# A change to a kernel

A Trainium2 kernel in raw Bass. Each change is traced through the code before it is run; then its result is given, and at the end why.

## The inputs

From the reference program:

~~~python
D_MODEL = 1024
BATCH = 1
SEQ = 256
DEPTH = 1
CHUNK = 64
CONV_CH = D_MODEL
CONV_K = 31
D_INNER = 2 * D_MODEL
HEAD_DIM = 64
N_HEADS = D_INNER // HEAD_DIM
N_GROUPS = 8
HEADS_PER_GROUP = N_HEADS // N_GROUPS
D_STATE = 128
SSM_CONV_K = 4
XBC_CH = D_INNER + 2 * N_GROUPS * D_STATE
FFN_HIDDEN = ((8 * D_MODEL // 3 + 255) // 256) * 256
RMS_EPS = 1e-6
LN_EPS = 1e-5
OFF_Z = 2 * CONV_CH
OFF_XBC = OFF_Z + D_INNER
OFF_DT = OFF_XBC + XBC_CH
OFF_GATE = OFF_DT + N_HEADS
IN_COLS = OFF_GATE + 2 * D_MODEL
LRU_HEADS = 16
LRU_HEAD_DIM = 64
D_LRU = LRU_HEADS * LRU_HEAD_DIM
SC_GROUPS = 8
SC_GROUP_DIM = 64
D_SC = SC_GROUPS * SC_GROUP_DIM
D_MIX = D_LRU + D_SC
D_IN = 2 * D_LRU + 3 * D_SC
LRU_CONV_WIDTH = 4
SC_CONV_WIDTH = 3
RG_C = 8.0
D_FF = 3 * D_MODEL
FFN_CONV_WIDTH = 3
EPS = 1e-6
_drawn_inputs = setup_inputs
def setup_inputs(seed=0):
    out = dict(first_inputs(seed))
    for name, value in second_inputs(seed + 1).items():
        if name != "x":
            out[name + "_2"] = value
    return out
def setup_inputs(seed=0):
    import zlib
    import numpy as np
    out = dict(_drawn_inputs(seed))
    spreads = {}
    factors = {'gate_b': 8.0,
     'glu_b': 4.783,
     'conv_ln_b': 5.726,
     'conv_pw_b': 3.452,
     'ssm_conv_b': 2.689,
     'norm1_g_2': 5.926,
     'lru_conv_b_2': 27.568,
     'lru_ba_2': 64.0,
     'lru_bx_2': 64.0,
     'norm2_g_2': 46.376,
     'final_g_2': 7.493}
    for name, (base, spread) in spreads.items():
        noise = np.random.default_rng([zlib.crc32(name.encode()), seed]).standard_normal(out[name].shape)
        drawn = base * np.exp(spread * noise) if base else spread * noise
        out[name] = jnp.asarray(drawn.astype(out[name].dtype))
    for name, factor in factors.items():
        out[name] = (out[name] * factor).astype(out[name].dtype)
    return out
~~~

## The kernel

This version passes the check below. Parts that the changes do not touch are left out, as marked.

~~~python
from contextlib import ExitStack
import numpy as np
import concourse.bass as bass
from concourse import mybir
F32 = mybir.dt.float32
F32R = mybir.dt.float32r
ALU = mybir.AluOpType
ACT = mybir.ActivationFunctionType
P = 128
T = 256
D = 1024
KD = D // P
TT = T // P
PIECE = 8 * P
RING = 8
LEAD = 6
# ... lines 17 to 21 left out
GROUPS = 8
HEADS = 32
HPG = HEADS // GROUPS
HD = 64
D_INNER = 2 * D
SSM_K = 4
# ... lines 28 to 36 left out
FFN_K = 3
# ... lines 38 to 40 left out
GLU0 = 0
SSM0 = GLU0 + 2 * KD
TURN0 = SSM0 + 6
EARLY = 3
LOOP0 = TURN0 + 6 + EARLY
GATES0 = LOOP0 + 8 * (GROUPS - 2)
# ... lines 47 to 56 left out
LRUG0 = SC0 + 3 * KSC
OUT2 = LRUG0 + KD
UP2 = OUT2 + KD + KSC
DOWN2 = UP2 + 2 * KF2
# ... lines 61 to 66 stand in the diff
PARAMS = [("mix_pre_g", KD), ("glu_b", 2 * KD), ("conv_dw_w", KD * CONV_K), ("conv_dw_b", KD),
          ("conv_ln_g", KD), ("conv_ln_b", KD), ("conv_pw_b", KD), ("ssm_conv_w", 32 * SSM_K),
          ("ssm_conv_b", 32), ("d_skip", 16), ("ssm_norm_g", 16), ("gate_b", 2 * KD), ("mix_post_g", KD),
          ("ffn_pre_g", KD), ("ffn_post_g", KD), ("norm1_g_2", KD), ("lru_conv_w_2", KD * LRU_K),
# ... lines 71 to 73 left out
AT = {}
# ... lines 75 to 79 left out
def stream_order():
    packed = (0, 1, 3, 4, 6, 7), (2, 5)
    loop = TURN0 + 6
    last = loop + 8 * (GROUPS - 2)
    gate = [last + n for n in range(2 * KD + 2) if n not in packed[1]]
    order = list(range(TURN0 + 6 + EARLY))
    for s in range(6):
        order[TURN0 + TURN_IN[s]] = TURN0 + s
    for n in range(EARLY):
        order[TURN0 + TURN_GATE[n]] = gate[n]
    for i in range(GROUPS - 2):
        turn = dict(zip(IN_AT + OUT_AT, packed[0] + packed[1]))
        order += [loop + 8 * i + turn[n] for n in range(8)]
    rest = gate[EARLY:]
    order += [last + packed[1][OUT_AT.index(n)] if n in OUT_AT else rest.pop(0) for n in range(TAIL0 - GATES0)]
    order += range(TAIL0, PIECES)
    assert sorted(order) == list(range(PIECES))
    return order
def drained_by(g, s):
    if isinstance(g, int) and g < 2:
# ... lines 100 to 106 stand in the diff
        self.sem, self.n, self.turn = sem, 0, None
    def value(self):
        return self.n if self.turn is None else self.n + self.per * self.turn
    def up(self, instruction):
        instruction.then_inc(self.sem, 1)
        self.n += 1
        return self.value()
    def enter(self, turn, per):
        self.turn, self.per, self.start = turn, per, self.n
    def leave(self, turns):
        assert self.n - self.start == self.per, (self.n - self.start, self.per)
        self.n, self.turn = self.start + self.per * turns, None
def hybrid_kernel(nc, x_in, weights, params_in, w_dt, lru_w, consts, out):
    cs_dram = nc.dram_tensor("cs_dram", [HEADS + HPG, T], F32).ap()
    stack = ExitStack()
    with stack:
        def sb(name, shape, dt=F32, scope=stack):
            return scope.enter_context(nc.sbuf_tensor(name, shape, dt))
        def sem(name):
            return stack.enter_context(nc.semaphore(name))
        raw = sb("raw", [P, RING, PIECE])
        w_hi = sb("w_hi", [P, RING, PIECE], F32R)
        w_lo = sb("w_lo", [P, RING, PIECE], F32R)
        x = sb("x", [P, KD, T])
        h = sb("h", [P, KD, 2 * T], F32R)
        h_lo, h_hi = h[:, :, 0:T], h[:, :, T:2 * T]
        par = sb("par", [P, NPAR])
        cst = sb("cst", [P, 5 * P])
        half = sb("half", [P, TT])
# ... lines 136 to 139 left out
        scale = sb("scale", [P, TT])
# ... lines 141 to 158 left out
        gates = sb("gates", [P, 2 * KD, T], scope=s3)
        ubuf = sb("ubuf", [P, 4, SSM_K - 1 + T], scope=s3)
        gb = sb("gb", [P, 4, T], scope=s3)
        zs = sb("zs", [P, 2, T], scope=s3)
# ... lines 163 to 166 left out
        y = sb("y", [P, 2, T], scope=s3)
        ysq = sb("ysq", [P, 2, T], scope=s3)
        yn = sb("yn", [P, 2, T], scope=s3)
        mixed = sb("mixed", [P, KD, T], scope=s3)
        hf = mixed
        part = sb("part", [P, 2, T], scope=s3)
        wdt = sb("wdt", [P, KD, HEADS], scope=s3)
        tok = sb("tok", [P, 5, HEADS], scope=s3)
        stack_of = sb("stack_of", [P, HEADS], scope=s3)
        dt_parts = ysq[:, 0, :]
        ysum = sb("ysum", [P, TT], scope=s3)
        s3.close()
        s4 = ExitStack()
        hid = sb("hid", [P, KF2, 2 * T], F32R, s4)
        hid_lo, hid_hi = hid[:, :, 0:T], hid[:, :, T:2 * T]
        stage3 = sb("stage3", [P, 2, T], scope=s4)
        s4.close()
        s5 = ExitStack()
        ig = sb("ig", [P, KD, T], scope=s5)
        a_t = sb("a_t", [P, KD, T], scope=s5)
        th = sb("th", [P, KD, T], scope=s5)
        bd = sb("bd", [P, KD, 2, P], scope=s5)
        sc = sb("sc", [P, KSC, T], scope=s5)
        lru = sb("lru", [P, KD, T], scope=s5)
# ... lines 191 to 203 left out
        A = [stack.enter_context(nc.psum_tensor(f"A{i}", [P, 512], F32)) for i in range(4)]
# ... lines 205 to 240 left out
        loaded = [sem(f"loaded{i}") for i in range(RING)]
        x_loaded = [sem(f"x_loaded{quarter}") for quarter in range(4)]
        const_loaded, wdt_loaded = sem("const_loaded"), sem("wdt_loaded")
        gain_loaded, gained, first_scaled = sem("gain_loaded"), sem("gained"), sem("first_scaled")
# ... lines 245 to 250 stand in the diff
        staged, stage_hi, operand_ready = sem("staged"), sem("stage_hi"), sem("operand_ready")
        act_steps, dve_steps, pool_steps = sem("act_steps"), sem("dve_steps"), sem("pool_steps")
        dt_raw_ready, dt_raw_used, cs_ready, tok_psum, scale_read = (
# ... lines 254 to 258 left out
        gate_ready, pairs_drained, drained = sem("gate_ready"), sem("pairs_drained"), sem("drained")
# ... lines 260 to 282 left out
        def col(name, c, n=1):
            return par[:, AT[name] + c:AT[name] + c + n]
# ... lines 285 to 288 left out
        def _(sp_):
            def load_x(quarter):
                ks = slice(quarter * 2, quarter * 2 + 2)
                sp_.dma_start(x[:, ks, :], x_in[:, ks, :]).then_inc(x_loaded[quarter], 16)
            def load_first_piece(half_w, landed):
                at = slice(half_w * PIECE // 2, (half_w + 1) * PIECE // 2)
                sp_.dma_start(raw[:, 0, at], weights[0, :, 0, at]).then_inc(landed, 16)
            load_x(0)
            load_first_piece(0, first_half)
            load_x(1)
            load_x(2)
            load_first_piece(1, loaded[0])
            load_x(3)
            sp_.dma_start(cst[:, 0:2 * P], consts[:, 0:2 * P]).then_inc(const_loaded, 16)
            for p, src in enumerate(stream_order()):
                if p == 0:
                    assert src == 0
                    continue
                s = p % RING
# ... lines 308 to 313 stand in the diff
                if p == 1:
                    sp_.dma_start(wdt[:, :, :], w_dt).then_inc(wdt_loaded, 16)
                    sp_.dma_start(cst[:, 2 * P:], consts[:, 2 * P:]).then_inc(mask_loaded, 16)
                    sp_.dma_start(par[:, EARLY_PAR:], params_in[:, EARLY_PAR:]).then_inc(par_loaded, 16)
            for c in range(0, DVE_OUT, 2):
                sp_.wait_ge(out_ready, c // 2 + 1)
                sp_.dma_start(out[:, c:c + 2, :], m_wide[:, c:c + 2, :]).then_inc(stored, 16)
            sp_.wait_ge(stored, 16 * (DVE_OUT // 2 + KD - DVE_OUT))
        @block.gpsimd
        def _(pool):
# ... lines 324 to 326 left out
            nc.gpsimd.memset(ubuf[:, :, 0:SSM_K - 1], 0.0).then_inc(constants_written, 1)
            nc.gpsimd.memset(gates[0:HEADS, 8, :], 1.0).then_inc(constants_written, 1)
            pool.wait_ge(constants_written, 5)
            def rsqrt(n):
                pool.wait_ge(mean_ready, n)
                nc.gpsimd.tensor_tensor(scale[:, :], moment[:, :], half[:, :], ALU.pow).then_inc(scale_ready, 1)
            rsqrt(1)
            pool.wait_ge(const_loaded, 16)
            nc.gpsimd.tensor_tensor(stack_of[:, :], ident[:, 0:HEADS], ident[:, HEADS:2 * HEADS], ALU.add).then_inc(pool_steps, 1)
            for q in range(2, 4):
# ... lines 337 to 343 stand in the diff
                pool.wait_ge(weighted, c + 1)
                nc.gpsimd.tensor_tensor(m_wide[:, c, :], m_wide[:, c, :], rs, ALU.mult).then_inc(pool_out, 1)
        @block.tensor
        def _(pe):
            mm = nc.tensor.matmul
            def tile(slot, j, hi, lo, dst, first, last, free=False):
                wh = w_hi[:, slot, j * P:(j + 1) * P]
                wl = w_lo[:, slot, j * P:(j + 1) * P]
                mm(dst, wh, lo, start=first, stop=False, skip_group_check=free)
                mm(dst, wh, hi, start=False, stop=False, skip_group_check=free)
                return mm(dst, wl, hi, start=False, stop=last, skip_group_check=free)
            def native_loaded(p, turn=0):
                pe.wait_ge(loaded[p % RING], 16 * (p // RING + 1) + 16 * turn)
            def native_piece(p, dst, operand, ready=None):
                native_loaded(p)
                for k in range(KD):
                    if ready is not None:
                        pe.wait_ge(ready, k + 1)
# ... lines 362 to 368 stand in the diff
                    ins = tile(p % RING, k, hi[:, k, :], lo[:, k, :], dst, k == 0, k == KD - 1)
                ins.then_inc(pieces_done, 1)
            def wide_piece(p, turn, bank):
                pe.wait_ge(lo_ready, split_order(p, turn))
                for k in range(KD):
                    mm(bank, w_hi[:, p % RING, k * P:(k + 1) * P], h[:, k, :], start=k == 0, stop=False,
                       skip_group_check=True)
                    ins = mm(bank[:, 0:T], w_lo[:, p % RING, k * P:(k + 1) * P], h_hi[:, k, :], start=False,
                             stop=k == KD - 1, skip_group_check=True)
                ins.then_inc(pieces_done, 1)
# ... lines 379 to 381 left out
            def two_pieces(p, bank0, bank1, hi, lo, ready, n):
                pe.wait_ge(lo_ready, split_order(p + 1))
                for k in range(KD):
                    pe.wait_ge(ready, n + k + 1)
                    for j, bank in enumerate((bank0, bank1)):
                        ins = tile((p + j) % RING, k, hi[:, k, :], lo[:, k, :], bank, k == 0, k == KD - 1)
                        if k == KD - 1:
                            ins.then_inc(pieces_done, 1)
# ... lines 390 to 404 left out
            def scaled_four(p, operand, summed_n, norm_n, banks, norm_bank):
                pe.wait_ge(lo_ready, split_order(p + 3))
                for k in range(KD):
                    at = slice(k * P, (k + 1) * P)
                    pe.wait_ge(stage_hi, operand + k + 1)
# ... lines 410 to 413 left out
                    for j in range(4):
                        ins = mm(banks[j], w_hi[:, (p + j) % RING, at], h_lo[:, k, :], start=False, stop=k == KD - 1)
                        if k == KD - 1:
                            ins.then_inc(pieces_done, 1)
# ... lines 418 to 444 left out
            ins.then_inc(pieces_done, 1)
# ... lines 446 to 454 left out
            ins.then_inc(pieces_done, 1)
# ... lines 456 to 460 left out
            for c in range(1, KD):
                for j in range(2):
                    if c >= 2:
                        pe.wait_ge(pairs_drained, c - 1)
                    p, dst = GLU0 + 2 * c + j, A[2 * (c % 2) + j][:, 0:T]
# ... lines 466 to 469 left out
                    if p == GLU0 + 5:
                        pe.wait_ge(stack_ready, 1)
                        pe.wait_ge(dt_scaled, 1)
                        mm(B[0:HEADS, 1, 0:T], stack_of[:, :], dt_parts, start=True, stop=True).then_inc(dt_raw_ready, 1)
            def step_transposes():
# ... lines 475 to 477 left out
                for n, src in enumerate([dtw[0:HEADS, 0, 0:P], dtw[0:HEADS, 0, P:T], dtw[0:HEADS, 1, 0:P],
                                         dtw[0:HEADS, 1, P:T], dtw[0:HEADS, 2, 0:P]]):
                    ins = nc.tensor.transpose(A[3][:, n * HEADS:(n + 1) * HEADS], src, ident[0:HEADS, 0:HEADS])
                ins.then_inc(tok_psum, 1)
            def ring_bank(o):
                return A[o % 3][:, 0:T]
            def single(p, o, turn=0, g=0):
                if o >= 3:
                    pe.wait_ge(drained, o - 2 + 6 * g)
                else:
                    pe.wait_ge(pairs_drained, KD - 1 if o < 2 else KD)
                chunk_piece(p, turn, ring_bank(o), h_hi, h_lo)
            for o in range(6):
                single(SSM0 + o, o)
                if o == 1:
                    step_transposes()
                    pe.wait_ge(dt_raw_used, 1)
                    pe.wait_ge(constants_written, 4)
                    clear_accumulators()
            def cb(g):
                pe.wait_ge(silu_ready, 4 * g + 2)
                pe.wait_ge(scale_read, g + 1)
                mm(A[3][:, 0:T], gb[:, 0, 0:P], gb[:, 1, :], start=True, stop=True)
                mm(A[3][:, T:T + P], gb[:, 0, P:T], gb[:, 1, P:T], start=True, stop=True).then_inc(cb_ready, 1)
# ... lines 502 to 509 left out
            def y_products(g):
                pe.wait_ge(m_ready, g + 1)
                for r in range(HPG):
                    rows = slice(HD * (r % 2), HD * (r % 2) + HD)
                    at = (r // 2) * T
# ... lines 515 to 526 left out
            def out_piece(p, turn, g, c, between=None):
# ... lines 528 to 534 left out
                ins.then_inc(pieces_done, 1)
            chain = {1: cb, 2: x_transposes, 3: y_products, 5: y_scale}
            def group_turn(g, base, t):
                for s in range(6):
                    single(base + IN_AT[s], 6 + EARLY + s, t, g)
                    if s in (1, 4):
                        out_piece(base + OUT_AT[s // 4], t, g - 1, s // 4, g if s == 4 else None)
                    if s in chain:
                        chain[s](g)
            first_chain = {1: cb, 3: x_transposes, 5: y_products, 7: y_transposes, 8: y_scale}
            for n in range(6 + EARLY):
                single(TURN0 + n, 6 + n)
                if n in first_chain:
                    first_chain[n](0)
            with pe.Fori(0, GROUPS - 2) as i:
                group_turn(i + 1, LOOP0, i)
            g = GROUPS - 1
            for s in range(2 * KD - EARLY):
                single(GATES0 + GATE_AT[s], 6 * GROUPS + EARLY + s)
                if s in (1, 4):
                    out_piece(GATES0 + OUT_AT[s // 4], 0, g - 1, s // 4, g if s == 4 else None)
                if s in chain:
                    chain[s](g)
                if s == 9:
                    pe.wait_ge(scale_read, GROUPS + 1)
# ... lines 560 to 567 left out
            pe.wait_ge(drained, 6 * GROUPS + 2 * KD - 1)
            two_pieces(PW0, ring_bank(64), ring_bank(65), conv_hi, conv_lo, conv_low, 0)
            for m in range(2, KD):
                if m < 3:
                    pe.wait_ge(drained, 6 * GROUPS + 2 * KD - 2 + m)
# ... lines 573 to 604 left out
            def down_turns(p, turns, operand, drained_by_now, drained_n):
                for n in range(turns * KD):
                    i, m = n // KD, n % KD
                    pe.wait_ge(lo_ready, split_order(p + n))
# ... lines 609 to 614 left out
                    ins.then_inc(pieces_done, 1)
            done1 = 3 * KD
            down_turns(DOWN1, 2, done1, staged, STAGED_FFN1 + KF - 3)
            for n in range(DOWN1_REST * KD):
                p = DOWN1 + 2 * KD + n // 8
                m, k = n // DOWN1_REST, n % DOWN1_REST
                if n % 8 == 0:
                    pe.wait_ge(lo_ready, split_order(p))
# ... lines 623 to 625 left out
                if n % 8 == 7:
                    ins.then_inc(pieces_done, 1)
# ... lines 628 to 668 left out
            for n in range(KSC * KD):
                p = OUT2 + n // 8
                m, k = n // KSC, n % KSC
                if n % 8 == 0:
                    pe.wait_ge(lo_ready, split_order(p))
# ... lines 674 to 676 left out
                if n % 8 == 7:
                    ins.then_inc(pieces_done, 1)
            for m in range(KD):
                p = OUT2 + KSC + m
                pe.wait_ge(lo_ready, split_order(p))
# ... lines 682 to 687 left out
                ins.then_inc(pieces_done, 1)
            ops += KD
            pe.wait_ge(lo_ready, split_order(UP2 + 3))
            pe.wait_ge(x_new, 2 * KD + 7)
            for k in range(KD):
                pe.wait_ge(operand_ready, ops + k + 1)
                for j in range(4):
                    ins = tile((UP2 + j) % RING, k, weighted_hi[:, k, :], weighted_lo[:, k, :], UP2_BANKS[j], k == 0,
                               k == KD - 1)
                    if k == KD - 1:
                        ins.then_inc(pieces_done, 1)
# ... lines 699 to 715 left out
            for m in range(KD):
                p = DOWN2 + 2 * KD + m
                pe.wait_ge(lo_ready, split_order(p))
                if m == 0:
                    pe.wait_ge(operand_ready, ops + KD + KF2)
                for k in range(8):
                    ins = down_tile(p % RING, k, 2 * KD + k, m, False, k == 7)
                ins.then_inc(pieces_done, 1)
            spread_residual(8, 16, 7 * KD, B[:, 2, :], 0, norm_bank=B[:, 1, :])
            for t in range(TT):
                ins = nc.tensor.transpose(pool_rstd[:, t * P:(t + 1) * P], scale[:, t:t + 1].to_broadcast([P, P]), ident)
            ins.then_inc(rstd_ready, 1)
        @block.scalar
        def _(act):
            F = nc.scalar.activation
            own = Count(act_steps)
# ... lines 732 to 742 stand in the diff
            act.dma_start(par[:, 0:EARLY_PAR], params_in[:, 0:EARLY_PAR]).then_inc(gain_loaded, 16)
            for c in range(KD):
                act.wait_ge(x_loaded[c // 2], 16)
                F(acc[:, c, :], x[:, c, :], ACT.Square).then_inc(squares_ready, 1)
            for k in range(KD):
                act.wait_ge(staged, k + 1)
                F(h_hi[:, k, :], hf[:, k, :], ACT.Copy).then_inc(stage_hi, 1)
            act.wait_ge(rstd_ready, 1)
            F(rs, up1_rstd, ACT.Copy).then_inc(first_scale, 1)
# ... lines 752 to 755 left out
            for c in range(KD):
# ... lines 757 to 759 left out
                else:
                    split_hi(p + LEAD - 1)
                    act.wait_ge(pieces_done, p + 1)
                if c >= 2:
                    act.wait_ge(pairs_drained, c - 1)
                F(stage2[:, c % 2, :], A[2 * (c % 2)][:, 0:T] if c else stage2[:, 0, :], ACT.Sigmoid,
                  bias=col("glu_b", KD + c)).then_inc(gate_ready, 1)
# ... lines 767 to 769 left out
                if c == 2:
                    act.wait_ge(dt_raw_ready, 1)
                    F(dtw[0:HEADS, 3, :], B[0:HEADS, 1, 0:T], ACT.Identity,
                      bias=par[0:HEADS, AT["dt_bias"]:AT["dt_bias"] + 1]).then_inc(dt_raw_used, 1)
                    act.wait_ge(dt_raw_used, 1)
                    n = own.up(F(dtw[0:HEADS, 4, :], dtw[0:HEADS, 3, :], ACT.Abs))
                    act.wait_ge(act_steps, n)
                    F(dtw[0:HEADS, 5, :], dtw[0:HEADS, 4, :], ACT.Exp, scale=-1.0).then_inc(dt_exp, 1)
                    F(dtw[0:HEADS, 6, 0:1], par[0:HEADS, AT["a_log"]:AT["a_log"] + 1], ACT.Exp).then_inc(dt_exp, 1)
                if c == 6:
                    act.wait_ge(cs_ready, 1)
                    act.dma_start(cs_dram[0:HEADS, :], dtw[0:HEADS, 1, :]).then_inc(cs_stored, 16)
                    act.dma_start(cs_dram[HEADS:, :], dtw[0:HPG, 1, :]).then_inc(cs_stored, 16)
            act.wait_ge(cs_stored, 32)
            def load_csrow(g):
                at = slice(g * HPG, (g + 1) * HPG) if isinstance(g, int) else bass.ds(g * HPG, HPG)
                src = cs_dram[at, :]
                act.dma_start(csrow[:, :, :], src.partition_broadcast(P)).then_inc(csrow_loaded, 16)
            def drain_input(s, o, p, turn):
                act.wait_ge(pieces_done, p + 1 + 8 * turn)
                if s < 4:
                    F(ubuf[:, s, SSM_K - 1:], ring(o), ACT.Copy).then_inc(drained, 1)
                else:
                    F(zs[:, s - 4, :], ring(o), ACT.Silu).then_inc(drained, 1)
            def ring(o):
                return A[o % 3][:, 0:T]
            def first_taps(g, js=range(4)):
                act.wait_ge(drained, drained_by(g, 3))
                dyn = not isinstance(g, int)
                for j in js:
                    at = (g * 4 + j) * SSM_K + SSM_K - 1
                    w = dcol("ssm_conv_w", at) if dyn else col("ssm_conv_w", at)
                    b = dcol("ssm_conv_b", g * 4 + j) if dyn else col("ssm_conv_b", g * 4 + j)
                    F(gb[:, j, :], ubuf[:, j, SSM_K - 1:], ACT.Identity, scale=w, bias=b).then_inc(first_tap, 1)
# ... lines 804 to 806 left out
            def silu_bc(g):
                for j in (0, 1):
                    act.wait_ge(conv_ready, 4 * g + (j + 1))
                    F(gb[:, j, :], gb[:, j, :], ACT.Silu).then_inc(silu_ready, 1)
            def silu_x(g):
                for j in (2, 3):
                    act.wait_ge(conv_ready, 4 * g + (j + 1))
                    F(gb[:, j, :], gb[:, j, :], ACT.Silu).then_inc(silu_ready, 1)
            def exponents(g):
# ... lines 816 to 821 left out
                act.wait_ge(act_steps, n)
                load_csrow(g + 1)
            def decays(g):
                F(dec[:, :, :], dec[:, :, :], ACT.Exp, scale=-1.0).then_inc(dec_ready, 1)
# ... lines 826 to 835 left out
                    exponents(0)
                if s == 3:
                    first_taps(0)
            def group_turn(g, base, t):
                def split(n):
                    split_hi(base + n + LEAD, t)
                split(1)
                split(2)
                silu_bc(g)
                drain_input(0, 0, base + IN_AT[0], t)
                split(3)
                drain_input(1, 1, base + IN_AT[1], t)
                silu_x(g)
                decays(g)
                drain_input(2, 2, base + IN_AT[2], t)
                split(5)
                drain_input(3, 3, base + IN_AT[3], t)
                split(6)
                act.wait_ge(cb_used, g + 1)
                first_taps(g + 1, (0, 1))
                act.wait_ge(yz_ready, g + 1)
                first_taps(g + 1, (2, 3))
                y_squares(g)
                drain_input(4, 4, base + IN_AT[4], t)
                split(7)
                exponents(g + 1)
                drain_input(5, 5, base + IN_AT[5], t)
            def drain_gate(s, n, p, function=ACT.Identity):
                act.wait_ge(pieces_done, p + 1)
                F(gates[:, s, :], ring(n), function, bias=col("gate_b", s)).then_inc(drained, 1)
            def first_turn():
                split_hi(TURN0 + LEAD)
                silu_bc(0)
                silu_x(0)
                for n in range(6 + EARLY):
                    p = TURN0 + n
# ... lines 872 to 877 left out
                    if n in TURN_GATE:
                        drain_gate(TURN_GATE.index(n), n, p)
                    else:
                        drain_input(TURN_IN.index(n), n, p, 0)
                    if n + 1 < 6 + EARLY:
                        split_hi(p + 1 + LEAD)
                    if n == 6:
# ... lines 885 to 891 stand in the diff
            for n in range(3):
                split_hi(GATES0 + n + LEAD)
            silu_bc(g)
            def conv_operand(c):
                act.wait_ge(conv_norm, c + 1)
                F(acc[:, c, :], acc[:, c, :], ACT.Silu, bias=col("conv_ln_b", c)).then_inc(conv_operand_ready, 1)
                act.wait_ge(conv_operand_ready, c + 1)
                F(conv_hi[:, c, :], acc[:, c, :], ACT.Copy).then_inc(conv_high, 1)
            for n in range(2 * KD - EARLY):
# ... lines 901 to 907 left out
                if n == 4:
                    y_squares(g)
                    act.wait_ge(drained, 6 * GROUPS + KD)
                    F(gates[:, 0:KD, :], gates[:, 0:KD, :], ACT.Sigmoid).then_inc(gates_ready, 1)
# ... lines 912 to 917 left out
            act.wait_ge(csrow_loaded, 16 * (GROUPS + 1))
            staged_n = KD
            def mixed_high(m):
                act.wait_ge(mixed_ready, m + 1)
                F(h_hi[:, m, :], mixed[:, m, :], ACT.Copy).then_inc(stage_hi, 1)
# ... lines 923 to 928 left out
            def copy_and_square(src, dst_copy, dst_square):
                F(dst_square, src, ACT.Square).then_inc(squares_ready, 1)
                F(dst_copy, src, ACT.Copy).then_inc(m_copied, 1)
            for m in range(KD):
                split_hi(MIX0 + m + LEAD)
                act.wait_ge(pieces_done, MIX0 + m + 1)
# ... lines 935 to 943 left out
            def scaled_operand(n, gain, norm_n, scale_of_token, ahead):
                for c in range(KD):
                    act.wait_ge(x_new, n + c + 1)
                    F(h_hi[:, c, :], x[:, c, :], ACT.Identity, scale=col(gain, c)).then_inc(stage_hi, 1)
# ... lines 948 to 951 left out
                F(rs, scale_of_token, ACT.Copy).then_inc(rs_ready, 1)
            scaled_operand(0, "ffn_pre_g", 12, up1_rstd, range(UP1 + LEAD, UP1 + UP_LEAD))
            def ffn_pair(p, turn, n, dst):
                act.wait_ge(scaled, n - (STAGED_FFN1 - 1))
                F(stage2[:, (p // 2) % 2, :], stage2[:, (p // 2) % 2, :], ACT.Silu).then_inc(gate_ready, 1)
                split_hi(p + 1 + UP_LEAD, turn)
                act.wait_ge(staged, n + 1)
                F(dst, stage[:, (p // 2) % 2, :], ACT.Copy).then_inc(stage_hi, 1)
            def ffn_wide_pair(j, i, n, dst):
                p = UP1 + 2 * j
                for half_ in range(2):
                    act.wait_ge(pieces_done, p + half_ + 1 + 8 * i)
                    F(stage3[:, half_, :], UP1_WIDE[2 * (j % 4) + half_][:, T:2 * T],
                      ACT.Copy).then_inc(up_half, 1)
# ... lines 966 to 1006 left out
            at = slice(AT["lru_bx_2"], AT["lru_bx_2"] + KD)
# ... lines 1008 to 1010 left out
            def lru_first_tap(c):
                act.wait_ge(copied, c + 1)
                F(xp[:, c, 0:T], u2[:, c % 2, LRU_K - 1:], ACT.Identity, scale=col("lru_conv_w_2", c * LRU_K + LRU_K - 1),
                  bias=col("lru_conv_b_2", c)).then_inc(lru_tap, 1)
# ... lines 1015 to 1041 left out
            for c in range(KD):
                act.wait_ge(scaled, KF + c + 1)
                F(stage2[:, c % 2, :], stage2[:, c % 2, :], ACT.Gelu_apprx_tanh).then_inc(gelu_ready, 1)
                if 1 <= c <= KSC:
                    act.wait_ge(sc_free, 1)
                    F(sc_hi[:, c - 1, :], sc[:, c - 1, :], ACT.Copy).then_inc(sc_high, 1)
                if c < LEAD:
                    split_hi(OUT2 + c)
            act.wait_ge(pieces_done, OUT2)
            for c in range(KD):
                act.wait_ge(lru_ready, c + 1)
                F(h_hi[:, c, :], lru[:, c, :], ACT.Copy).then_inc(stage_hi, 1)
            for c in range(KD):
# ... lines 1055 to 1058 left out
                F(weighted_hi[:, c, :], x[:, c, :], ACT.Identity, scale=col("norm2_g_2", c)).then_inc(stage_hi, 1)
            for p in range(UP2 - 1, UP2 + 2):
                split_hi(p + LEAD)
            for k in range(KD):
                act.wait_ge(staged, staged_n + k + 1)
                F(h_hi[:, k, :], staging(k), ACT.Copy).then_inc(stage_hi, 1)
            staged_n += KD
            F(rs, rstd, ACT.Copy).then_inc(rs_ready, 1)
            def hid2_high(n, b):
                act.wait_ge(staged, n + (staged_n + 1))
                at = slice(n, n + 1) if isinstance(n, int) else bass.ds(n, 1)
                F(hid_hi[:, at, :].rearrange("p a t -> p (a t)"), stage[:, b, :], ACT.Copy).then_inc(stage_hi, 1)
# ... lines 1071 to 1073 left out
            def ffn2_pair(j, i, first=False, early=False):
# ... lines 1075 to 1077 left out
                for half_ in range(2):
                    if early:
                        act.wait_ge(early_scaled, 2 * j + half_ + 1)
                    else:
                        act.wait_ge(pieces_done, p + half_ + 1 + 8 * i)
                    if half_ == 0:
                        act.wait_ge(staged, n + (staged_n - 1))
                    at = n * (2 * FFN_K) + (half_ * FFN_K + 2)
                    w2 = col("ffn_conv_w_2", at) if isinstance(n, int) else dcol("ffn_conv_w_2", at)
                    src = early_up[:, 2 * j + half_, :] if early else UP2_BANKS[2 * j + half_]
                    F(tap[half_][:, b, :], src, ACT.Identity, scale=w2).then_inc(tap_ready, 1)
# ... lines 1089 to 1105 left out
            for c in range(KD):
                act.wait_ge(x_new, 3 * KD + c + 1)
                F(sq_wide[:, c, 0:T], x[:, c, :], ACT.Square).then_inc(squares_ready, 1)
                F(m_wide[:, c, :], x[:, c, :], ACT.Identity, scale=col("final_g_2", c)).then_inc(weighted, 1)
            act.wait_ge(rstd_ready, 17)
            F(rs, pool_rstd, ACT.Copy).then_inc(last_scale, 1)
# ... lines 1112 to 1115 left out
        def _(dve):
            V = nc.vector
            own = Count(dve_steps)
# ... lines 1119 to 1125 stand in the diff
                V.tensor_tensor(w_lo[:, s, :], raw[:, s, :], w_hi[:, s, :].bitcast(F32), ALU.subtract).then_inc(lo_ready, 1)
            def operand_low(n, src, hi, lo):
                dve.wait_ge(stage_hi, n + 1)
                V.tensor_tensor(lo, src, hi.bitcast(F32), ALU.subtract).then_inc(operand_ready, 1)
            def moment_of(n, count, eps, src=sums):
                dve.wait_ge(sums_ready, n)
                return V.tensor_scalar(moment[:, :], src, 1.0 / count, eps, ALU.mult, ALU.add)
            def taps(c, ks, bias=None, start=None):
# ... lines 1134 to 1142 left out
                for n, k in enumerate(ks):
                    dst = parts[n % 2]
# ... lines 1145 to 1170 left out
            def add_squares_up():
                after(square_sum_at[1])
                V.tensor_tensor(sq_sum[:, 0, :], sq_sum[:, 0, :], sq_sum[:, 1, :], ALU.add).then_inc(squares_summed, 1)
            def add_next_to_last(src, n0):
# ... lines 1175 to 1178 left out
                V.tensor_tensor(sq_sum[:, 0, :], sq_sum[:, 0, :], src[:, KD - 2, 0:T], ALU.add).then_inc(squares_summed, 1)
# ... lines 1180 to 1185 left out
            for c in range(KD):
                dve.wait_ge(x_loaded[c // 2], 16)
                V.tensor_scalar(v[:, c, PAD:], x[:, c, :], col("mix_pre_g", c), None, ALU.mult).then_inc(gained, 1)
# ... lines 1189 to 1270 left out
            def conv_inputs(g, js):
                dyn = not isinstance(g, int)
                def w(j, k):
                    at = (g * 4 + j) * SSM_K + k
                    return dcol("ssm_conv_w", at) if dyn else col("ssm_conv_w", at)
                last = {}
                for k in range(SSM_K - 1):
                    for j in js:
                        src = ubuf[:, j, k:k + T]
# ... lines 1280 to 1349 left out
                    taps(g + 1, LONG_TAPS[:2], start="sum")
# ... lines 1351 to 1360 left out
                    taps(g + 1, turn_taps[:6], start="sum")
# ... lines 1362 to 1398 left out
            taps(0, LOOP_TAPS[:12], start="sum")
# ... lines 1400 to 1559 left out
            with dve.Fori(1, UP1_TURNS) as i:
                own.enter(i - 1, 12)
                for j in range(4):
                    at = bass.ds(i * 4 + j, 1)
# ... lines 1564 to 1729 left out
            def hid2_low(n, b):
                dve.wait_ge(stage_hi, n + (hi_n + 1))
                at = slice(n, n + 1) if isinstance(n, int) else bass.ds(n, 1)
# ... lines 1733 to 1735 left out
            def ffn2_pair(j, i, first=False, early=False):
# ... lines 1737 to 1740 left out
                for k, half_ in ((1, 0), (1, 1), (0, 0), (0, 1)):
# ... lines 1742 to 1746 left out
                    at = n * (2 * FFN_K) + (half_ * FFN_K + k)
                    w = col("ffn_conv_w_2", at) if isinstance(n, int) else dcol("ffn_conv_w_2", at)
                    src = early_up[:, 2 * j + half_, 0:T - sh] if early else UP2_BANKS[2 * j + half_][:, 0:T - sh]
# ... lines 1750 to 1794 left out
def _tiles(w, ks, by_row=False):
    order = [(k, m) for k in ks for m in range(8)] if by_row else [(k, m) for m in range(8) for k in ks]
# ... lines 1797 to 1806 left out
        for base in (xbc, 2 * D):
# ... lines 1808 to 1845 left out
def pack_params(a):
# ... lines 1847 to 1850 left out
    def grouped(w):
        t = w.reshape(w.shape[0], -1, P)
        nx = D_INNER // P
        order = [c for g in range(GROUPS) for c in (nx + g, nx + GROUPS + g, 2 * g, 2 * g + 1)]
# ... lines 1855 to 1865 left out
def kernel(**inputs):
# ... lines 1867 to 1869 left out
    at = 2 * D + D_INNER + 2 * D_INNER
# ... lines 1871 to 1893 left out
~~~

## The check

Each version is built for the chip and then run in the instruction-level simulator with its race detector on. The run must end, and the outputs must be finite and agree with the reference within bounds. A version can fail by a data race, a semaphore race, a deadlock, NaN or inf, wrong values, a read of memory that it has not written, or a refusal by the build. The simulator fills memory that was never written with NaN and refuses most reads of bytes that still belong to an earlier tile.

## Change 1, to the kernel above

~~~diff
--- before.py
+++ after.py
@@ -61,6 +61,8 @@
 PIECES = DOWN2 + KF2
 GLU_NATIVE = (0, 1, 2, 3, 9)
 NATIVE = frozenset(GLU_NATIVE) | frozenset([LOOP0 + 8 * i + n for i in range(GROUPS - 1) for n in OUT_AT]) | frozenset(range(TAIL0, PW0))
+LOW_AT = (1, 4, 7)
+LOW = [LOOP0 + 8 * i + n for i in range(GROUPS - 1) for n in LOW_AT if LOOP0 + 8 * i + n < GATES0 + LEAD]
 UP1_TURNS = 2 * KF // RING
 UP2_TURNS = 2 * KF2 // RING
 DOWN1_REST = KF - 2 * KD
@@ -100,7 +102,9 @@
         return 6 + TURN_IN[s] + 1 if g else s + 1
     return g * 6 + (EARLY + s + 1)
 def split_order(p, turn=0):
-    return sum(q not in NATIVE for q in range(p)) + 1 + (6 if p < GATES0 else 8) * turn
+    return sum(q not in NATIVE and q not in LOW for q in range(p)) + 1 + (6 - len(LOW_AT) if p < GATES0 else 8) * turn
+def low_turn(p):
+    return (p - LOOP0) // RING + 1
 STAGED_FFN1 = KD
 class Count:
     def __init__(self, sem):
@@ -245,6 +249,8 @@
         par_loaded, first_scale = sem("par_loaded"), sem("first_scale")
         first_half, mask_loaded = sem("first_half"), sem("mask_loaded")
         hi_ready, lo_ready, pieces_done = sem("hi_ready"), sem("lo_ready"), sem("pieces_done")
+        neg_ready = sem("neg_ready")
+        low_added = {n: sem(f"low_added{n}") for n in LOW_AT}
         constants_written = sem("constants_written")
         squares_ready, sums_ready, squares_summed = sem("squares_ready"), sem("sums_ready"), sem("squares_summed")
         mean_ready, scale_ready, rstd_ready = sem("mean_ready"), sem("scale_ready"), sem("rstd_ready")
@@ -308,6 +314,8 @@
                 if p >= RING:
                     if p - RING in NATIVE:
                         sp_.wait_ge(pieces_done, p - RING + 1)
+                    elif p - RING in LOW:
+                        sp_.wait_ge(low_added[(p - RING - LOOP0) % RING], 16 * low_turn(p - RING))
                     else:
                         sp_.wait_ge(lo_ready, split_order(p - RING))
                 sp_.dma_start(raw[:, s, :], weights[src // 2, :, src % 2, :]).then_inc(loaded[s], 16)
@@ -337,7 +345,19 @@
                 pool.wait_ge(pool_steps, q - 1)
                 nc.gpsimd.tensor_tensor(stack_of[:, :], stack_of[:, :], ident[:, q * HEADS:(q + 1) * HEADS],
                                         ALU.add).then_inc(pool_steps if q == 2 else stack_ready, 1)
-            for n in range(2, 17):
+            def add_raw(p):
+                pool.wait_ge(neg_ready, LOW.index(p) + 1)
+                nc.gpsimd.dma_start(w_lo[:, p % RING, :], raw[:, p % RING, :],
+                                    accum_op=ALU.add).then_inc(low_added[(p - LOOP0) % RING], 16)
+            add_raw(LOOP0 + 1)
+            rsqrt(2)
+            add_raw(LOOP0 + 4)
+            for i in range(GROUPS - 2):
+                add_raw(LOOP0 + 8 * i + 7)
+                add_raw(LOOP0 + 8 * i + 9)
+                add_raw(LOOP0 + 8 * i + 12)
+                rsqrt(i + 3)
+            for n in range(GROUPS + 1, 17):
                 rsqrt(n)
             pool.wait_ge(last_scale, 1)
             for c in range(DVE_OUT, KD):
@@ -362,7 +382,10 @@
                     ins = mm(dst, raw[:, p % RING, k * P:(k + 1) * P], operand[:, k, :], start=k == 0, stop=k == KD - 1)
                 ins.then_inc(pieces_done, 1)
             def chunk_piece(p, turn, dst, hi, lo, operand=None):
-                pe.wait_ge(lo_ready, split_order(p, turn))
+                if p in LOW:
+                    pe.wait_ge(low_added[(p - LOOP0) % RING], 16 * low_turn(p) + 16 * turn)
+                else:
+                    pe.wait_ge(lo_ready, split_order(p, turn))
                 for k in range(KD):
                     if operand is not None:
                         pe.wait_ge(operand_ready, operand + k + 1)
@@ -732,11 +755,20 @@
             def split_hi(p, turn=0):
                 if p >= PIECES or p in NATIVE:
                     return
+                if p in LOW:
+                    return split_neg(p, turn)
                 s = p % RING
                 act.wait_ge(loaded[s], 16 * (p // RING + 1) + 16 * turn)
                 if p >= RING:
                     act.wait_ge(pieces_done, p + 1 - RING + 8 * turn)
                 F(w_hi[:, s, :], raw[:, s, :], ACT.Copy).then_inc(hi_ready, 1)
+            def split_neg(p, turn=0):
+                s = p % RING
+                act.wait_ge(loaded[s], 16 * (p // RING + 1) + 16 * turn)
+                act.wait_ge(pieces_done, p + 1 - RING + 8 * turn)
+                n = own.up(F(w_hi[:, s, :], raw[:, s, :], ACT.Copy))
+                act.wait_ge(act_steps, n)
+                F(w_lo[:, s, :], w_hi[:, s, :].bitcast(F32), ACT.Copy, scale=-1.0).then_inc(neg_ready, 1)
             def split_stage(n, dst, turn=0, per=0):
                 act.wait_ge(staged, n + 1 + per * turn)
                 F(dst, stage[:, n % 2, :], ACT.Copy).then_inc(stage_hi, 1)
@@ -885,7 +917,7 @@
                         exponents(1)
             first_turn()
             with act.Fori(0, GROUPS - 2) as i:
-                own.enter(i, 3 * HPG)
+                own.enter(i, 3 * HPG + len(LOW_AT))
                 group_turn(i + 1, LOOP0, i)
                 own.leave(GROUPS - 2)
             g = GROUPS - 1
@@ -1119,7 +1151,7 @@
             def after(value):
                 dve.wait_ge(dve_steps, value)
             def split_lo(p, turn=0):
-                if p >= PIECES or p in NATIVE:
+                if p >= PIECES or p in NATIVE or p in LOW:
                     return
                 s = p % RING
                 dve.wait_ge(hi_ready, split_order(p, turn))
~~~

### Trace

1. The diff, in order.
- Constants: LOW_AT = (1, 4, 7), and LOW, the pieces from LOOP0 on at those positions, below GATES0 + LEAD.
- `split_order` skips LOW and steps 6 - 3 per loop turn. `low_turn` is new.
- Semaphores: `neg_ready` and three `low_added`, for positions 1, 4, 7.
- SP: the reload of a `raw` slot waits on `low_added` when the old piece is LOW.
- Pool: `add_raw` is an accumulating DMA from `raw` into `w_lo`. It is interleaved with `rsqrt(2)` to `rsqrt(8)`, and the later loop starts at GROUPS + 1.
- PE: `chunk_piece` waits on `low_added` for LOW.
- ACT: `split_neg` writes `w_hi`, then -`w_hi` into `w_lo`. `own.enter` gets 3 more per turn.
- DVE: `split_lo` returns for LOW.

2. Piece numbers. SSM0 = 16, TURN0 = 22, LOOP0 = 31, GATES0 = 79. LOW is limited by < 85: 32, 35, 38, then 40, 43, 46, and so on to 72, 75, 78, then 80, 83. That is 18 + 2 = 20. The order in PE's `group_turn`, with outputs after s = 1 and s = 4, and ACT's splits 1, 2, 3, 5, 6, 7 at LEAD 6 (positions 7, 0, 1, 3, 4, 5 mod 8), put the native outputs at 2 and 6. None of 1, 4, 7 is native.

3. Does `split_order` still match? The ordinary split positions in a turn are 0, 3, 5: three, and 6 - 3 = 3. Turn 5 of the loop splits up to 31 + 40 + 13 = 84: 79 ordinary, 80 LOW, 81 native, 82 ordinary, 83 LOW, 84 ordinary. The same pattern holds through the last turn. Piece 85 is native and 86 is ordinary, outside LOW by the bound. The bound < GATES0 + LEAD is therefore exactly where ACT's loop stops; the counts agree.

4. Pool's list: 32, 35, then for i = 0: 38, 40, 43; i = 3: 62, 64, 67; i = 5: 78, 80, 83. Twenty in LOW order, so `LOW.index(p) + 1` runs 1 to 20 as ACT raises `neg_ready`. ACT in `first_turn` splits 29 + n: 32 at n = 3, 35 at n = 6. In loop turn 0 it splits 38, 39, 40, 42, 43, 44. Equal order.

5. `low_added` values. Position 1: 32 gives 16, 40 gives 32, 80 gives (49 // 8 + 1) * 16 = 112. PE in turn i waits 16 + 16i on piece 32's form, reaching 96 at turn 5 (piece 72), then 112 outside the loop. Position 7 starts with 38 at 16 and ends with 78 at 96. Position 4 ends with 83 at 112. SP loads 40 after 16 on position 1, and 88 after 112.

6. Can two DMAs on one semaphore mix their partial increments? The Trainium skill's DMA page warns that two DMAs in flight on one semaphore can satisfy a wait early. The add of 40 needs `neg_ready`, for which ACT waited `pieces_done` >= 33. PE finished 32 only after `low_added[1]` >= 16. The first DMA is thus complete before the second is issued, and one semaphore per position keeps 32, 35 and 38 apart.

7. Data order on slot 0 for piece 40. ACT waits for the load and for piece 32's completion, writes `w_hi`, waits `act_steps`, reads `w_hi`, writes `w_lo`, raises `neg_ready`. Pool waits, then the DMA reads `raw` and `w_lo` and writes `w_lo`. PE waits the full 16 before reading both. SP reuses `raw` after the same count, which covers ACT's read of `raw` as well. For the first LOW piece 32, slot 0 held 24, whose `w_lo` DVE wrote and PE consumed; `pieces_done` >= 25 covers that. After 83, piece 91 again goes through `pieces_done` and `hi_ready`. No open pair appears.

8. ACT's counter. Each loop turn calls `split_neg` for positions 38, 40 and 43: three ups, and `enter` has 3 * HPG + 3 = 15. The assertion in `leave` holds. The two ups in `first_turn` lie outside a Count turn. The printed waits on `act_steps` are ACT's own and take returned values.

9. Can the new blocking waits on Pool form a cycle? `scale_read` waits g + 1 and finally GROUPS + 1, and `rsqrt(2)` to `rsqrt(9)` belong to groups 0 to 7. Pool: add 32, `rsqrt(2)`, add 35. ACT reaches 32 at n = 3, while it issues `y_squares(0)` only at n = 6, so the mean comes later than `neg_ready` 1. Group 0's mean needs pieces up to about 30, none of them LOW. Add 35 then serves turn 0 position 4 and the load of 43.

10. In turn i ACT's order is split(1), split(3), split(6), then `y_squares(g)`, then split(7). Pool's order is add 38 + 8i, 40 + 8i, 43 + 8i, `rsqrt(i + 3)`. They agree. Turn 0: split(6) needs the load of 43, hence add 35, which follows `rsqrt(2)`, which depends on work of `first_turn`. Turn 1: split(6) is piece 51 and needs add 43, which is in turn 0. PE position 7 needs add 38, first in Pool's turn. Last turn: add 83, then `rsqrt(8)`, then `rsqrt(9)` to 16. No cycle closes.

11. Legality and value. `raw` is F32 and `w_lo` F32R. The DMA page says such a destination always casts, and that cast and accumulate both belong to GpSimd's queue, which issues this DMA. It does not say whether one DMA may do both. Rows are 1024 elements, under the 2048 maximum given for the accumulate unit, and each destination byte is named once. -`w_hi` is exact, so raw - hi results, the same as DVE's subtraction.

12. Which incidental orderings leave with DVE's LOW splits? PE no longer learns directly of DVE progress at those pieces. ACT's `ubuf` overwrites are covered by `conv_ready` in `silu_bc` and `silu_x`, `zs` by `yz_ready`, `gb` by `cb_used` and `yz_ready`. The waits in `x_transposes` and most of `y_scale` are left out, so that part is undecided.

13. Weighing: counts, slots and queue orders close at both ends of the loop. The riskiest new access is the accumulating DMA into `w_lo`, closed by `pool.wait_ge(neg_ready, LOW.index(p) + 1)` before it and PE's `low_added` wait after it. What remains is the cast with accumulate and the unprinted waits. The forecast is a pass.

Verdict before the run: it passes the check (chance of passing: 76 in 100).

### Result

The version passed the check. It also gave the right result on a Trainium2 chip.

## Why change 1 passed

A near version read memory that it had not written, or went out of bounds:

~~~text
RuntimeError: Attempt to read data for sbuf tensor w_lo (id: 8) accessed memory that's potentially conflicting with
  - w_raw (line 128, 
~~~

From that version to this one (the hunks that bear on the fault; 12 others are left out):

~~~diff
--- before.py
+++ after.py
@@ -131,8 +131,5 @@
         raw = sb("raw", [P, RING, PIECE])
         w_hi = sb("w_hi", [P, RING, PIECE], F32R)
-        s0 = ExitStack()
-        w_lo = sb("w_lo", [P, RING, PIECE], F32R, s0)
-        s0.close()
-        w_raw = sb("w_raw", [P, RING, PIECE])
+        w_lo = sb("w_lo", [P, RING, PIECE], F32R)
         x = sb("x", [P, KD, T])
         h = sb("h", [P, KD, 2 * T], F32R)
@@ -314,27 +307,16 @@
             load_x(3)
             sp_.dma_start(cst[:, 0:2 * P], consts[:, 0:2 * P]).then_inc(const_loaded, 16)
-            def load_low(p, src):
-                sp_.wait_ge(pieces_done, p - RING + 1)
-                sp_.dma_start(w_raw[:, p % RING, :], weights[src // 2, :, src % 2, :]).then_inc(loaded[p % RING], 16)
-            order = stream_order()
-            for p in sorted(range(PIECES), key=lambda p: p + 5.5 if p in LOW else p):
-                src = order[p]
+            for p, src in enumerate(stream_order()):
                 if p == 0:
                     assert src == 0
                     continue
                 s = p % RING
-                if p in LOW:
-                    load_low(p, src)
-                    continue
-                q = p - RING
-                if q in LOW:
-                    sp_.wait_ge(neg_ready, LOW.index(q) + 1)
-                    while q in LOW:
-                        q -= RING
-                if q >= 0:
-                    if q in NATIVE:
-                        sp_.wait_ge(pieces_done, q + 1)
+                if p >= RING:
+                    if p - RING in NATIVE:
+                        sp_.wait_ge(pieces_done, p - RING + 1)
+                    elif p - RING in LOW:
+                        sp_.wait_ge(low_added[(p - RING - LOOP0) % RING], 16 * low_turn(p - RING))
                     else:
-                        sp_.wait_ge(lo_ready, split_order(q))
+                        sp_.wait_ge(lo_ready, split_order(p - RING))
                 sp_.dma_start(raw[:, s, :], weights[src // 2, :, src % 2, :]).then_inc(loaded[s], 16)
                 if p == 1:
@@ -366,5 +348,5 @@
             def add_raw(p):
                 pool.wait_ge(neg_ready, LOW.index(p) + 1)
-                nc.gpsimd.dma_start(w_lo[:, p % RING, :], w_hi[:, p % RING, :],
+                nc.gpsimd.dma_start(w_lo[:, p % RING, :], raw[:, p % RING, :],
                                     accum_op=ALU.add).then_inc(low_added[(p - LOOP0) % RING], 16)
             add_raw(LOOP0 + 1)
@@ -792,5 +766,8 @@
                 s = p % RING
                 act.wait_ge(loaded[s], 16 * (p // RING + 1) + 16 * turn)
-                F(w_hi[:, s, :], w_raw[:, s, :], ACT.Copy, scale=-1.0).then_inc(neg_ready, 1)
+                act.wait_ge(pieces_done, p + 1 - RING + 8 * turn)
+                n = own.up(F(w_hi[:, s, :], raw[:, s, :], ACT.Copy))
+                act.wait_ge(act_steps, n)
+                F(w_lo[:, s, :], w_hi[:, s, :].bitcast(F32), ACT.Copy, scale=-1.0).then_inc(neg_ready, 1)
             def split_stage(n, dst, turn=0, per=0):
                 act.wait_ge(staged, n + 1 + per * turn)
~~~

The riskiest access is the accumulating DMA `nc.gpsimd.dma_start(w_lo[:, p % RING, :], raw[:, p % RING, :], accum_op=ALU.add)`. By the Trainium skill's DMA page it reads its destination before writing it. Those bytes must therefore already be valid under the name `w_lo`.

ACT supplies them with `F(w_lo[:, s, :], w_hi[:, s, :].bitcast(F32), ACT.Copy, scale=-1.0).then_inc(neg_ready, 1)`. `w_lo` also keeps its own bytes through `w_lo = sb("w_lo", [P, RING, PIECE], F32R)`. Pool's `neg_ready` wait precedes the DMA, and PE waits for the full `low_added` count.

The near version closed `s0` after allocating `w_lo`, so `w_raw` took the same bytes. `load_low` wrote a LOW piece as `w_raw`, and `split_neg` wrote only `w_hi`. For such a piece, the first access to its bytes under the name `w_lo` was then the accumulate's destination read, likely the refused one; the message names both tensors but its printed part names no instruction. The deciding rule, from the message and the check, is that the simulator refuses most reads, under an older name, of bytes last belonging to another tensor. Whether the near version computes correctly on a chip is not run.

The trace in hindsight. The forecast was right. Step 7 decided it: ACT "writes `w_lo`, raises `neg_ready`", and only then the DMA "reads `raw` and `w_lo`". Steps 2 to 6, 8 and 10 fit the code: 20 LOW pieces, counts 112, 96 and 112, and 15 steps per turn. The result settles step 11's doubt, since cast and accumulate in one DMA built and gave right values on the chip. The simulator reported no race through the unprinted waits of step 12. Step 9's assignment of `rsqrt(2)` to `rsqrt(9)` to the groups, and step 12, rested partly on left-out lines.

To carry over. When a compute step is replaced by an accumulating DMA, treat the destination as an input: find which instruction last wrote those bytes, under that same tensor name, and the wait that orders it before the DMA.
